# Prompt dilated-attention schedule and the dense-to-decode hand-over of gate units

A Trainium2 kernel in raw Bass, reviewed for correctness before it was run.

## The reference

~~~python
import math
import jax, jax.numpy as jnp
from jax import lax
import numpy as np
D_MODEL = 2048
BATCH = 1
SEQ = 256
DEPTH = 1
DEC_BATCH = 8
DEC_SEQ = 8
PAST_LEN = 2048
PAGE_SIZE = 128
HEAD_DIM = 128
H_FOX = 8
DIL_PAIRS = ((128, 1), (512, 4), (2048, 16))
N_GROUPS = 3
H_PER_GROUP = 4
H_DIL = N_GROUPS * H_PER_GROUP
N_BUCKETS = 32
MAX_DISTANCE = 2048
D_FF = -(-(8 * D_MODEL) // (3 * 256)) * 256
D_FOX = H_FOX * HEAD_DIM
D_DIL = H_DIL * HEAD_DIM
D_DIL_OUT = H_PER_GROUP * HEAD_DIM
IN_SPLITS = (D_FOX, 2 * D_FOX, 3 * D_FOX, 3 * D_FOX + H_FOX, 3 * D_FOX + H_FOX + D_DIL, 3 * D_FOX + H_FOX + 2 * D_DIL)
D_IN = 3 * D_FOX + H_FOX + 3 * D_DIL
Q_BLOCK = 128
ATTN_SCALE = HEAD_DIM ** -0.5
RMS_EPS = 1e-6
NEG_INF = -1e30
FORGET_BIAS_INIT = 7.0
kernel_name = 'fox_dilated_hybrid_step'
def rmsnorm(x, g):
    xf = x.astype(jnp.float32)
    y = xf * lax.rsqrt(jnp.mean(xf * xf, axis=-1, keepdims=True) + RMS_EPS)
    return (y * g.astype(jnp.float32)).astype(x.dtype)
def t5_bucket(dist):
    max_exact = N_BUCKETS // 2
    d_f = jnp.maximum(dist, 1).astype(jnp.float32)
    large = max_exact + (jnp.log(d_f / max_exact) / math.log(MAX_DISTANCE / max_exact) * (N_BUCKETS - max_exact)).astype(jnp.int32)
    return jnp.where(dist < max_exact, dist, jnp.minimum(large, N_BUCKETS - 1))
def swiglu(h, w_gate_up, w_down):
    gu = jnp.einsum('bsd,df->bsf', h, w_gate_up)
    g, u = jnp.split(gu, 2, axis=-1)
    return jnp.einsum('bsf,fd->bsd', jax.nn.silu(g) * u, w_down)
def project_in(h, w_in, b_forget):
    B, S, _ = h.shape
    proj = jnp.einsum('bsd,de->bse', h, w_in)
    q_f, k_f, v_f, f_logit, q_d, k_d, v_d = jnp.split(proj, IN_SPLITS, axis=-1)
    fox = lambda t: t.reshape(B, S, H_FOX, HEAD_DIM)
    dil = lambda t: t.reshape(B, S, N_GROUPS, H_PER_GROUP, HEAD_DIM)
    log_f = jax.nn.log_sigmoid((f_logit + b_forget).astype(jnp.float32))
    return fox(q_f), fox(k_f), fox(v_f), log_f, dil(q_d), dil(k_d), dil(v_d)
def fox_attend(q, k, v, bias_q, bias_k, q_pos, k_pos):
    s = jnp.einsum('bqhd,bshd->bhqs', q, k).astype(jnp.float32) * ATTN_SCALE
    s = s + jnp.transpose(bias_q, (0, 2, 1))[:, :, :, None] + jnp.transpose(bias_k, (0, 2, 1))[:, :, None, :]
    causal = k_pos[None, :] <= q_pos[:, None]
    s = jnp.where(causal[None, None], s, NEG_INF)
    p = jax.nn.softmax(s, axis=-1)
    return jnp.einsum('bhqs,bshd->bqhd', p.astype(v.dtype), v)
def fox_prompt(q, k, v, log_f):
    B, S = q.shape[:2]
    n_blk = S // Q_BLOCK
    c = jnp.cumsum(log_f, axis=1)
    k_pos = jnp.arange(S, dtype=jnp.int32)
    q_blocks = q.reshape(B, n_blk, Q_BLOCK, H_FOX, HEAD_DIM).swapaxes(0, 1)
    c_blocks = c.reshape(B, n_blk, Q_BLOCK, H_FOX).swapaxes(0, 1)
    starts = jnp.arange(n_blk, dtype=jnp.int32) * Q_BLOCK
    def body(args):
        q_blk, c_blk, start = args
        q_pos = start + jnp.arange(Q_BLOCK, dtype=jnp.int32)
        return fox_attend(q_blk, k, v, c_blk, -c, q_pos, k_pos)
    o = lax.map(body, (q_blocks, c_blocks, starts))
    return o.swapaxes(0, 1).reshape(B, S, H_FOX, HEAD_DIM)
def fox_sample(q, k_new, v_new, log_f_new, cache_k, cache_v, cache_logf, page_table):
    B, T = q.shape[:2]
    past_k = cache_k[page_table].reshape(B, -1, H_FOX, HEAD_DIM)
    past_v = cache_v[page_table].reshape(B, -1, H_FOX, HEAD_DIM)
    past_lf = cache_logf[page_table].reshape(B, -1, H_FOX).astype(jnp.float32)
    P = past_k.shape[1]
    k_all = jnp.concatenate([past_k, k_new.astype(past_k.dtype)], axis=1)
    v_all = jnp.concatenate([past_v, v_new.astype(past_v.dtype)], axis=1)
    g_new = jnp.cumsum(log_f_new, axis=1)
    past_suffix = jnp.flip(jnp.cumsum(jnp.flip(past_lf, axis=1), axis=1), axis=1) - past_lf
    bias_k = jnp.concatenate([past_suffix, -g_new], axis=1)
    q_pos = P + jnp.arange(T, dtype=jnp.int32)
    k_pos = jnp.arange(P + T, dtype=jnp.int32)
    return fox_attend(q, k_all, v_all, g_new, bias_k, q_pos, k_pos)
def dilated_group_attend(q, k_all, v_all, q_idx, window, dil, table_g):
    n_steps = window // dil + 1
    steps = jnp.arange(n_steps, dtype=jnp.int32)
    idx = q_idx[:, None] - steps[None, :] * dil
    valid = idx >= 0
    idx_c = jnp.maximum(idx, 0)
    kg = k_all[:, idx_c]
    vg = v_all[:, idx_c]
    rel = table_g[t5_bucket(steps * dil)]
    s = jnp.einsum('bqhd,bqnhd->bhqn', q, kg).astype(jnp.float32) * ATTN_SCALE
    s = s + rel.astype(jnp.float32).T[None, :, None, :]
    s = jnp.where(valid[None, None], s, NEG_INF)
    lse = jax.nn.logsumexp(s, axis=-1)
    p = jnp.exp(s - lse[..., None])
    o = jnp.einsum('bhqn,bqnhd->bqhd', p.astype(vg.dtype), vg)
    return o, jnp.transpose(lse, (0, 2, 1))
def combine_groups(outs, lses):
    w = jax.nn.softmax(jnp.stack(lses, axis=0), axis=0)
    o = jnp.stack(outs, axis=0)
    return jnp.einsum('gbqh,gbqhd->bqhd', w.astype(o.dtype), o)
def group_tables(rel_bias_table):
    return [rel_bias_table[:, g * H_PER_GROUP:(g + 1) * H_PER_GROUP] for g in range(N_GROUPS)]
def dilated_prompt(q_d, k_d, v_d, rel_bias_table):
    B, S = q_d.shape[:2]
    n_blk = S // Q_BLOCK
    tables = group_tables(rel_bias_table)
    k_groups = [k_d[:, :, g] for g in range(N_GROUPS)]
    v_groups = [v_d[:, :, g] for g in range(N_GROUPS)]
    q_blocks = q_d.reshape(B, n_blk, Q_BLOCK, N_GROUPS, H_PER_GROUP, HEAD_DIM).swapaxes(0, 1)
    starts = jnp.arange(n_blk, dtype=jnp.int32) * Q_BLOCK
    def body(args):
        q_blk, start = args
        q_idx = start + jnp.arange(Q_BLOCK, dtype=jnp.int32)
        outs, lses = [], []
        for g, (window, dil) in enumerate(DIL_PAIRS):
            o, l = dilated_group_attend(q_blk[:, :, g], k_groups[g], v_groups[g], q_idx, window, dil, tables[g])
            outs.append(o)
            lses.append(l)
        return combine_groups(outs, lses)
    o = lax.map(body, (q_blocks, starts))
    return o.swapaxes(0, 1).reshape(B, S, H_PER_GROUP, HEAD_DIM)
def dilated_sample(q_d, k_alls, v_alls, buf_lens, rel_bias_table):
    T = q_d.shape[1]
    tables = group_tables(rel_bias_table)
    outs, lses = [], []
    for g, (window, dil) in enumerate(DIL_PAIRS):
        q_idx = buf_lens[g] + jnp.arange(T, dtype=jnp.int32)
        o, l = dilated_group_attend(q_d[:, :, g], k_alls[g], v_alls[g], q_idx, window, dil, tables[g])
        outs.append(o)
        lses.append(l)
    return combine_groups(outs, lses)
def merge_out(h, o_fox, o_dil, w_gate, b_gate, w_o_fox, w_o_dil, w_out):
    B, S, _ = h.shape
    gates = jax.nn.sigmoid(jnp.einsum('bsd,de->bse', h, w_gate) + b_gate)
    g_fox, g_dil = jnp.split(gates, 2, axis=-1)
    y_fox = jnp.einsum('bse,ed->bsd', o_fox.reshape(B, S, D_FOX), w_o_fox)
    y_dil = jnp.einsum('bse,ed->bsd', o_dil.reshape(B, S, D_DIL_OUT), w_o_dil)
    return jnp.einsum('bse,ed->bsd', g_fox * y_fox + g_dil * y_dil, w_out)
def mixer_prompt(h, rel_bias_table, w_in, b_forget, w_gate, b_gate, w_o_fox, w_o_dil, w_out):
    q_f, k_f, v_f, log_f, q_d, k_d, v_d = project_in(h, w_in, b_forget)
    o_fox = fox_prompt(q_f, k_f, v_f, log_f)
    o_dil = dilated_prompt(q_d, k_d, v_d, rel_bias_table)
    y = merge_out(h, o_fox, o_dil, w_gate, b_gate, w_o_fox, w_o_dil, w_out)
    S = h.shape[1]
    win_rows = []
    for g, (window, _) in enumerate(DIL_PAIRS):
        keep = min(window, S)
        win_rows.append(k_d[:, S - keep:, g])
        win_rows.append(v_d[:, S - keep:, g])
    return y, (k_f, v_f, log_f), win_rows
def mixer_sample(h, cache_k, cache_v, cache_logf, page_table, win_k, win_v, rel_bias_table,
                 w_in, b_forget, w_gate, b_gate, w_o_fox, w_o_dil, w_out):
    q_f, k_f, v_f, log_f, q_d, k_d, v_d = project_in(h, w_in, b_forget)
    o_fox = fox_sample(q_f, k_f, v_f, log_f, cache_k, cache_v, cache_logf, page_table)
    k_alls = [jnp.concatenate([win_k[g], k_d[:, :, g].astype(win_k[g].dtype)], axis=1) for g in range(N_GROUPS)]
    v_alls = [jnp.concatenate([win_v[g], v_d[:, :, g].astype(win_v[g].dtype)], axis=1) for g in range(N_GROUPS)]
    buf_lens = [win_k[g].shape[1] for g in range(N_GROUPS)]
    o_dil = dilated_sample(q_d, k_alls, v_alls, buf_lens, rel_bias_table)
    y = merge_out(h, o_fox, o_dil, w_gate, b_gate, w_o_fox, w_o_dil, w_out)
    win_rows = []
    for g in range(N_GROUPS):
        win_rows.append(k_alls[g][:, -buf_lens[g]:])
        win_rows.append(v_alls[g][:, -buf_lens[g]:])
    return y, (k_f, v_f, log_f), win_rows
def finish_layer(x, m, g_post_mix, g_pre_ffn, g_post_ffn, w_gate_up, w_down):
    x = x + rmsnorm(m, g_post_mix)
    return x + rmsnorm(swiglu(rmsnorm(x, g_pre_ffn), w_gate_up, w_down), g_post_ffn)
def stack_layers(rows, i):
    return jnp.stack([r[i] for r in rows], axis=0)
def setup_inputs(seed: int = 0) -> dict:
    key = jax.random.key(seed)
    ks = jax.random.split(key, 32)
    f32 = jnp.float32
    n_pages = PAST_LEN // PAGE_SIZE
    n_used = DEC_BATCH * n_pages
    n_phys = n_used + max(1, n_used // 4)
    def nrm(k, shape, scale):
        return jax.random.normal(k, shape, f32) * scale
    win_lens = [min(w, PAST_LEN) for (w, _) in DIL_PAIRS]
    page_table = jax.random.permutation(ks[5], n_phys)[:n_used].reshape(DEC_BATCH, n_pages).astype(jnp.int32)
    return {
        'x_prompt': nrm(ks[0], (BATCH, SEQ, D_MODEL), 1.0),
        'x_sample': nrm(ks[1], (DEC_BATCH, DEC_SEQ, D_MODEL), 1.0),
        'cache_fox_k': nrm(ks[2], (DEPTH, n_phys, PAGE_SIZE, H_FOX, HEAD_DIM), 1.0),
        'cache_fox_v': nrm(ks[3], (DEPTH, n_phys, PAGE_SIZE, H_FOX, HEAD_DIM), 1.0),
        'cache_fox_logf': jax.nn.log_sigmoid(FORGET_BIAS_INIT + nrm(ks[4], (DEPTH, n_phys, PAGE_SIZE, H_FOX), 1.0)),
        'page_table': page_table,
        'cache_win1_k': nrm(ks[6], (DEPTH, DEC_BATCH, win_lens[0], H_PER_GROUP, HEAD_DIM), 1.0),
        'cache_win1_v': nrm(ks[7], (DEPTH, DEC_BATCH, win_lens[0], H_PER_GROUP, HEAD_DIM), 1.0),
        'cache_win2_k': nrm(ks[8], (DEPTH, DEC_BATCH, win_lens[1], H_PER_GROUP, HEAD_DIM), 1.0),
        'cache_win2_v': nrm(ks[9], (DEPTH, DEC_BATCH, win_lens[1], H_PER_GROUP, HEAD_DIM), 1.0),
        'cache_win3_k': nrm(ks[10], (DEPTH, DEC_BATCH, win_lens[2], H_PER_GROUP, HEAD_DIM), 1.0),
        'cache_win3_v': nrm(ks[11], (DEPTH, DEC_BATCH, win_lens[2], H_PER_GROUP, HEAD_DIM), 1.0),
        'rel_bias_table': nrm(ks[12], (N_BUCKETS, H_DIL), 0.5),
        'norm_pre_mix': 1.0 + nrm(ks[13], (DEPTH, D_MODEL), 0.1),
        'norm_post_mix': 1.0 + nrm(ks[14], (DEPTH, D_MODEL), 0.1),
        'norm_pre_ffn': 1.0 + nrm(ks[15], (DEPTH, D_MODEL), 0.1),
        'norm_post_ffn': 1.0 + nrm(ks[16], (DEPTH, D_MODEL), 0.1),
        'w_in': nrm(ks[17], (DEPTH, D_MODEL, D_IN), D_MODEL ** -0.5),
        'b_forget': FORGET_BIAS_INIT + nrm(ks[18], (DEPTH, H_FOX), 0.5),
        'w_gate': nrm(ks[19], (DEPTH, D_MODEL, 2 * D_MODEL), D_MODEL ** -0.5),
        'b_gate': nrm(ks[20], (DEPTH, 2 * D_MODEL), 0.1),
        'w_o_fox': nrm(ks[21], (DEPTH, D_FOX, D_MODEL), D_FOX ** -0.5),
        'w_o_dil': nrm(ks[22], (DEPTH, D_DIL_OUT, D_MODEL), D_DIL_OUT ** -0.5),
        'w_out': nrm(ks[23], (DEPTH, D_MODEL, D_MODEL), D_MODEL ** -0.5),
        'w_gate_up': nrm(ks[24], (DEPTH, D_MODEL, 2 * D_FF), D_MODEL ** -0.5),
        'w_down': nrm(ks[25], (DEPTH, D_FF, D_MODEL), D_FF ** -0.5),
    }
def reference(x_prompt, x_sample, cache_fox_k, cache_fox_v, cache_fox_logf, page_table,
              cache_win1_k, cache_win1_v, cache_win2_k, cache_win2_v, cache_win3_k, cache_win3_v,
              rel_bias_table, norm_pre_mix, norm_post_mix, norm_pre_ffn, norm_post_ffn,
              w_in, b_forget, w_gate, b_gate, w_o_fox, w_o_dil, w_out, w_gate_up, w_down):
    xp, xs = x_prompt, x_sample
    fox_p_rows, fox_s_rows, win_p_rows, win_s_rows = [], [], [], []
    for l in range(DEPTH):
        mix_w = (w_in[l], b_forget[l], w_gate[l], b_gate[l], w_o_fox[l], w_o_dil[l], w_out[l])
        ffn_w = (norm_post_mix[l], norm_pre_ffn[l], norm_post_ffn[l], w_gate_up[l], w_down[l])
        m_p, fox_p, win_p = mixer_prompt(rmsnorm(xp, norm_pre_mix[l]), rel_bias_table, *mix_w)
        xp = finish_layer(xp, m_p, *ffn_w)
        m_s, fox_s, win_s = mixer_sample(
            rmsnorm(xs, norm_pre_mix[l]), cache_fox_k[l], cache_fox_v[l], cache_fox_logf[l], page_table,
            [cache_win1_k[l], cache_win2_k[l], cache_win3_k[l]],
            [cache_win1_v[l], cache_win2_v[l], cache_win3_v[l]],
            rel_bias_table, *mix_w)
        xs = finish_layer(xs, m_s, *ffn_w)
        fox_p_rows.append(fox_p)
        fox_s_rows.append(fox_s)
        win_p_rows.append(win_p)
        win_s_rows.append(win_s)
    return (xp, xs,
            stack_layers(fox_p_rows, 0), stack_layers(fox_p_rows, 1), stack_layers(fox_p_rows, 2),
            stack_layers(fox_s_rows, 0), stack_layers(fox_s_rows, 1), stack_layers(fox_s_rows, 2),
            stack_layers(win_p_rows, 0), stack_layers(win_p_rows, 1), stack_layers(win_p_rows, 2),
            stack_layers(win_p_rows, 3), stack_layers(win_p_rows, 4), stack_layers(win_p_rows, 5),
            stack_layers(win_s_rows, 0), stack_layers(win_s_rows, 1), stack_layers(win_s_rows, 2),
            stack_layers(win_s_rows, 3), stack_layers(win_s_rows, 4), stack_layers(win_s_rows, 5))
_drawn_inputs = setup_inputs
def setup_inputs(seed=0):
    import zlib
    import numpy as np
    out = dict(_drawn_inputs(seed))
    spreads = {}
    factors = {'cache_fox_logf': 6.176}
    for name, (base, spread) in spreads.items():
        noise = np.random.default_rng([zlib.crc32(name.encode()), seed]).standard_normal(out[name].shape)
        drawn = base * np.exp(spread * noise) if base else spread * noise
        out[name] = __import__('jax').numpy.asarray(drawn.astype(out[name].dtype))
    for name, factor in factors.items():
        out[name] = (out[name] * factor).astype(out[name].dtype)
    return out
~~~

## The kernel before

This version passed the check below.

Parts that the change does not touch are left out, as marked.

~~~python
from contextlib import ExitStack
import numpy as np
import concourse.bass as bass
from concourse import mybir
F32 = mybir.dt.float32
F32R = mybir.dt.float32r
U32 = mybir.dt.uint32
I32 = mybir.dt.int32
ALU = mybir.AluOpType
ACT = mybir.ActivationFunctionType
AX = mybir.AxisListType.X
P = 128
DM = 2048
KT = DM // P
SEQ, DB, DT = 256, 8, 8
NS = DB * DT
T = SEQ + NS
HD = 128
HF, HG, NG = 8, 4, 3
HDIL = HG * NG
NB = 32
DFF = 5632
FB = DFF // P
KQ = 11
PAST, PAGE = 2048, 128
NPG = PAST // PAGE
DIL = ((128, 1), (512, 4), (2048, 16))
SCALE = HD ** -0.5
EPS = 1e-6
NEG = -1e30
KO = HF + HG
NQ = HF + HDIL
KPG = NPG + 1 + 2 + 4
U_FQ, U_FK, U_FV = 0, 8, 16
U_DQ, U_DK, U_DV = 24, 36, 48
U_GATE = 60
U_O = U_GATE + 2 * KT
U_OUT = U_O + KT
U_UP = U_OUT + KT
U_DOWN = U_UP + 2 * FB
U_END = U_DOWN + 4 * KT
C_ID, C_REV, C_UP, C_LOW, C_CAUSAL, C_UPB, C_TRI, C_SEL, C_HSEL, C_MSK, C_END = 0, 128, 256, 384, 512, 640, 704, 832, 864, 992, 1000
# ... lines 43 to 65 left out
def bucket_picks():
    s = np.zeros((NB + 1, NG, DT, P + NS), np.float32)
    r = np.zeros((NB + 1, NG, 384), np.float32)
    for g, (window, dil) in enumerate(DIL):
        for q in range(DT):
            step = P + q // dil - np.arange(P)
# ... lines 72 to 82 left out
SPICK = NG * DT * (P + NS)
NPICK = SPICK + NG * 384
# ... lines 85 to 101 left out
def build(nc, I, O, scratch):
    with ExitStack() as ctx:
        sem_names = []
        def sem(name):
            sem_names.append(name)
            return ctx.enter_context(nc.semaphore(name))
# ... lines 108 to 164 left out
        f_pt = sb("f_pt", [P, 384], F32, M0 + 49664)
        d_prs = [sb(f"d_pr{n}", [P, NG, 384], F32, at_) for n, at_ in enumerate((M0 + 35840, X0))]
        d_pts = [sb(f"d_pt{n}", [P, NG, 384], F32, at_ + 4608) for n, at_ in enumerate((M0 + 35840, X0))]
        d_hs = [sb(f"d_h{n}", [P, 2, NG, SEQ], F32, at_ + 9216) for n, at_ in enumerate((M0 + 35840, X0))]
        rev = sb("rev", [P, P], F32, Y0 + 12672)
        Z = X0
        KRING, VRING = 3, 4
# ... lines 172 to 223 left out
        y_nat = sb("y_nat", [P, 3, DM], F32, M0 + 69120)
        ps = ctx.enter_context(nc.psum_tensor("ps", [P, 8, 512], F32))
        in_id, in_cols, in_pick, in_lf = sem("in_id"), sem("in_cols"), sem("in_pick"), sem("in_lf")
        in_x = [sem(f"in_x{t}") for t in range(3)]
        x_sq, x_dg, x_bc, drel_z, lfT_ok = [sem(x) for x in ("x_sq", "x_dg", "x_bc", "drel_z", "lfT_ok")]
        f_tr, sbd_st, drel_ld = sem("f_tr"), sem("sbd_st"), sem("drel_ld")
        neg_row = sem("neg_row")
        cols_t, cols_ok = sem("cols_t"), sem("cols_ok")
        x_tr, x_evd, x_eva = sem("x_tr"), sem("x_evd"), sem("x_eva")
        bias_mm, bias_ev, rvec_st, hank_st = sem("bias_mm"), sem("bias_ev"), sem("rvec_st"), sem("hank_st")
        ss_mm, rms_d, rms_a = sem("ss_mm"), sem("rms_d"), sem("rms_a")
        nrm_ready, nrm_hi, nrm_done = sem("nrm_ready"), sem("nrm_hi"), sem("nrm_done")
        xT_spill = sem("xT_spill")
        wf_h, wf_l, f_mm, lf_z, lf_exp, lf_ok, out_lf = [sem(x) for x in (
            "wf_h", "wf_l", "f_mm", "lf_z", "lf_exp", "lf_ok", "out_lf")]
        raw_ld = [sem("raw_ld0"), sem("raw_ld1")]
        hi_done, lo_done = sem("hi_done"), sem("lo_done")
        unit_done = sem("unit_done")
        acc_free = sem("acc_free")
        nat_t, nat_ev = sem("nat_t"), sem("nat_ev")
        k_out = [sem("k_out0"), sem("k_out1")]
        v_out = sem("v_out")
        vchain = sem("vchain")
        pa_pre, pa_cum, pa_free = sem("pa_pre"), sem("pa_cum"), sem("pa_free")
        pa_s, pa_m, pa_e, pa_p, pa_t, pa_c, pa_o = [sem(f"pa_{x}") for x in "smeptco"]
        pd_c, pd_free = sem("pd_c"), sem("pd_free")
        pd_h = [sem("pd_h0"), sem("pd_h1")]
        pd_s, pd_m, pd_e, pd_p, pd_t, pd_pc, pd_o = [sem(f"pd_{x}") for x in ("s", "m", "e", "p", "t", "pc", "o")]
        tab_ld, lfp_ld, lft_t, lft_ok, tot_ok, suf_mm, fbx_mm, fbx_ok, fb_st = [sem(x) for x in (
            "tab_ld", "lfp_ld", "lft_t", "lft_ok", "tot_ok", "suf_mm", "fbx_mm", "fbx_ok", "fb_st")]
        rel_mm, pre_ok, zero_sb, zero_ps = [sem(x) for x in ("rel_mm", "pre_ok", "zero_sb", "zero_ps")]
        k_ld = [sem(f"k_ld{i}") for i in range(KRING)]
        v_ld = [sem(f"v_ld{i}") for i in range(VRING)]
        fb_ld, vn_ld = sem("fb_ld"), sem("vn_ld")
        tr_a, tr_b, ke_a, ke_b = sem("tr_a"), sem("tr_b"), sem("ke_a"), sem("ke_b")
        qf_ok, qd_ok, sc_done, fnew_sc, f_ev, d_ev = [sem(x) for x in ("qf_ok", "qd_ok", "sc_done", "fnew_sc", "f_ev", "d_ev")]
        f_max, d_max, f_exp, d_exp, fr_ok, dp_ok = [sem(x) for x in ("f_max", "d_max", "f_exp", "d_exp", "fr_ok", "dp_ok")]
        pf_tr, pf_ev, pd_tr, pd_ev = sem("pf_tr"), sem("pf_ev"), sem("pd_tr"), sem("pd_ev")
        pv_done, nv_f, nv_d, of_ok, od_ok, o_tr, o_ev = [sem(x) for x in ("pv_done", "nv_f", "nv_d", "of_ok", "od_ok", "o_tr", "o_ev")]
        tick_ok = sem("tick_ok")
        g_st = [sem("g_st0"), sem("g_st1")]
        g_ld = [sem(f"g_ld{i}") for i in range(4)]
        g_half, os_h, o_sp = [sem(x) for x in ("g_half", "os_h", "o_sp")]
        sq_done, sq_added, res_d, res_p, up_hi, up_lo, x1_sq, x1_q4, x1_mm, x1_sum, gr_ok, rr_ok = [sem(x) for x in (
            "sq_done", "sq_added", "res_d", "res_p", "up_hi", "up_lo", "x1_sq", "x1_q4", "x1_mm", "x1_sum", "gr_ok", "rr_ok")]
        res_n = sem("res_n")
        y_g = sem("y_g")
        xT_ld, x1_st, sg_done, q_h, q_l, x1_ld = [sem(x) for x in ("xT_ld", "x1_st", "sg_done", "q_h", "q_l", "x1_ld")]
        y_tr, y_evd, y_eva, y_out, win_out = sem("y_tr"), sem("y_evd"), sem("y_eva"), sem("y_out"), sem("win_out")
        w_in, w_gate, w_out = I["w_in"][0], I["w_gate"][0], I["w_out"][0]
        w_up, w_down = I["w_gate_up"][0], I["w_down"][0]
        def kblocks(w):
            return w.rearrange("(k p) n -> p k n", p=P)
        fbd = nc.dram_tensor("scratch_fb", (HF, DT, DB, PAST), F32, kind="Internal").ap()
        sbd = nc.dram_tensor("scratch_bias", (NG, HG, DT, P + DT), F32, kind="Internal").ap()
        gsc = nc.dram_tensor("scratch_gates", (2 * KT, P, T), F32, kind="Internal").ap()
        U_DEC = U_GATE + 6
        STEPS = KPG + 1
        GATE_UNITS = (2, 3, 3, 3, 4, 3, 3, 3, 1)
        def pair_of(u):
            n = u - U_DQ
            return n // 18, n % 18 // 6, n % 6 // 2, n % 2
        def kv_of(u):
            if u < U_DQ:
                return u - U_FK if u >= U_FK else None
            if u >= U_GATE or pair_of(u)[1] == 0:
                return None
            return 2 * HF + 12 * pair_of(u)[0] + (u - U_DQ) % 18 - 6
        def raw_slot(p):
            return 0 if U_DEC // 2 <= p < U_O // 2 else p % 2
        def panel_pieces(p):
            return 4 if U_DEC // 2 < p < U_O // 2 else 2
        def panel_landed(p):
            return 16 * sum(panel_pieces(i) for i in range(p + 1) if raw_slot(i) == raw_slot(p))
        def panel_before(p):
            return max([i for i in range(p) if raw_slot(i) == raw_slot(p)], default=-1)
        FOX_AT, DIL_AT = 50, (88, 94, 119, 125)
        def fox_head(t, after):
            h, off = divmod(t - FOX_AT - after, 4)
            return h if off == 0 and 0 <= h < HF else None
        def dil_piece(t):
            for h, t0 in enumerate(DIL_AT):
                if t0 <= t < t0 + 6:
                    return h, t - t0
            return None, None
        def gate_work(q, n):
            u0, units = U_DEC + sum(GATE_UNITS[:q]), GATE_UNITS[q]
            steps = range(KT * units * n // STEPS, KT * units * (n + 1) // STEPS)
            return [(u0 + m // KT, m % KT) for m in steps]
        GATE_DONE = [STEPS * q + n for q in range(DB + 1) for n in range(STEPS) for _, k in gate_work(q, n) if k == KT - 1]
        def gates_done(q, n, late):
            return [U_DEC + m for m, step_ in enumerate(GATE_DONE) if step_ + 1 + late == STEPS * q + n]
        def splits_due(q, n, late):
            return [U_DEC + m + 2 for m, step_ in enumerate(GATE_DONE) if step_ + (4, 1)[m % 2] + late == STEPS * q + n]
        def piece_due(p, j):
            m = 2 * p - U_DEC - 2
            return min((GATE_DONE[m - 1] if m else -1) + 2 + 2 * j, GATE_DONE[m] + 1)
        HALVES = (slice(0, 6), slice(6, KQ))
        def hid_part(kq, n):
            return slice(KQ * kq + HALVES[n].start, KQ * kq + HALVES[n].stop)
        def wait_pos(eng, s, value):
            if not isinstance(value, int) or value > 0:
                eng.wait_ge(s, value)
        def loads_before(b, s, ring):
            return 16 * ((b * KPG + s) // ring + 1)
        def narrow(b, s):
            return b * (KPG - 1) + (s if s <= NPG else s - 1)
        GROUP_SC = (1, 2, 3, 4, 5, 6, 7, 8, 10, 12, 14, 15)
        def scored_before(b, g):
            old = b * 12 + g - 2
            return old // 12 * 15 + GROUP_SC[old % 12]
        def residues(s):
            if s == NPG:
                return [(0, 0, 0, 0)]
            if s <= NPG + 2:
                return [(r, 1, (s - NPG - 1) * 2 + r, 1 + (s - NPG - 1) * 2 + r) for r in range(2)]
            return [(r, 2, (s - NPG - 3) * 2 + r, 5 + (s - NPG - 3) * 2 + r) for r in range(2)]
        def strided(t, offset, dims):
            a = t[:]
            return bass.AP(a.tensor, a.offset + offset, [list(a.ap[0])] + [list(d) for d in dims])
        X1_AFTER = (8, 10, 12, 13)
        Y_BANKS = (4, 5, 6, 0, 1, 2, 3)
        Q_CHUNKS = ((0, 3), (3, 6), (6, 8))
        def evicted(m):
            return 3 * (m // 4) + {0: 1, 2: 2, 3: 3}[m % 4]
        block = ctx.enter_context(nc.Block())
        @block.sync
        def _(sp):
            sp.dma_start(ident[:], I["shape_consts"][:, C_ID:C_ID + P]).then_inc(in_id, 16)
            xp = I["x_prompt"][0].rearrange("(t p) d -> p t d", p=P)
            xs = I["x_sample"].rearrange("b t d -> (b t) d")
            sp.dma_start(x_nat[:, 0, :], xp[:, 0, :]).then_inc(in_x[0], 16)
            sp.dma_start(x_nat[:, 1, :], xp[:, 1, :]).then_inc(in_x[1], 16)
            sp.dma_start(x_nat[0:NS, 2, :], xs).then_inc(in_x[2], 16)
            for n, name in enumerate(("norm_pre_mix", "norm_post_mix", "norm_pre_ffn", "norm_post_ffn")):
                sp.dma_start(colraw[16 * n:16 * n + 16, :],
                             I[name][0].rearrange("(k p) -> k p", p=P)).then_inc(in_cols, 16)
            sp.dma_start(colraw[64:96, :], I["b_gate"][0].rearrange("(k p) -> k p", p=P)).then_inc(in_cols, 16)
            def load_panel(slot, free, parts):
                wait_pos(sp, lo_done, free)
                for k0, src in parts:
# ... lines 365 to 372 left out
            def store_gates(u0, u1):
                for u in range(max(u0, U_GATE), u1):
                    sp.wait_ge(acc_free, u + 3)
                    sp.dma_start(gsc[u - U_GATE], gst[:, u % 2, :]).then_inc(g_st[u % 2], 16)
            stored = U_GATE
            for p in range(U_O // 2):
                if p < U_DQ // 2:
                    w, c = w_in, 256 * p
                elif p < U_GATE // 2:
                    hp, kind, g, _ = pair_of(2 * p)
                    w, c = w_in, 3 * HF * HD + HF + HDIL * HD * kind + (HG * g + 2 * hp) * HD
                else:
                    w, c = w_gate, 256 * (p - U_GATE // 2)
                due = 2 * p - (4 if p < U_DEC // 2 else 2)
                store_gates(stored, due)
                stored = max(stored, due)
# ... lines 389 to 431 left out
        def _(pool):
# ... lines 433 to 564 left out
            pool.wait_ge(v_out, 16 * 9)
            pool.wait_ge(lo_done, U_DEC)
            pool.wait_ge(zero_sb, 1)
            def load_values(b, s):
# ... lines 569 to 626 left out
            def copy_piece(b, g, x, n, rows):
# ... lines 628 to 630 left out
                pool.dma_start(dst.rearrange("o (p n) -> (o p) n", p=P), src.rearrange("o (p n) -> (o p) n", p=P)).then_inc(win_out, 16)
            pieces = [(g, x, n, (w - DT) // (1, 2, 8)[g]) for g, (w, _) in enumerate(DIL) for n in range((1, 2, 8)[g]) for x in "kv"]
            n_win = DB * len(pieces)
            pool.memset(tick[:], 0.0).then_inc(tick_ok, 1)
            pool.wait_ge(tick_ok, 1)
            def copy_windows(b, quarters=0):
                for m, (g, x, n, rows) in enumerate(pieces):
                    unit = m * 18 // len(pieces)
                    if m % 3 == 1 and m // 3 < quarters:
# ... lines 640 to 650 left out
            copy_windows(DB - 1, 4)
            for g, (window, _) in enumerate(DIL):
                for x in "kv":
                    dst = O[f"win{g + 1}_{x}_sample"][0].rearrange("b w h d -> b w (h d)")[:, window - DT:window, :]
# ... lines 655 to 659 left out
        def _(pe):
# ... lines 661 to 734 left out
            def decode_setup(u):
                if u == 1:
# ... lines 737 to 743 left out
                    mm.then_inc(bias_mm, 1)
                    for c, (q0, q1) in enumerate(Q_CHUNKS):
                        for g in range(NG):
                            mm = pe.matmul(ps[32 * g:32 * g + HG, 5 + c, 0:(P + DT) * (q1 - q0)], tables[:, HG * g:HG * g + HG],
# ... lines 748 to 766 left out
                    pe.matmul(ps[0:8, 6, 0:P], lf[:, 0, :], upper[:], start=True, stop=True)
                    pe.matmul(ps[0:8, 6, P:SEQ], lf[:, 0, :], ones[:], start=True, stop=False)
                    pe.matmul(ps[0:8, 6, P:SEQ], lf[:, 1, :], upper[:], start=False, stop=True).then_inc(pa_cum, 1)
                    pe.matmul(ps[0:HF, 7, 0:NS], lf[0:NS, 2, :], upb[:], start=True, stop=True).then_inc(pa_cum, 1)
                elif u == 8:
                    pe.wait_ge(pa_pre, 1)
                    pe.wait_ge(tab_ld, 112)
                    pe.matmul(ps[:, 5, 0:NS], hsel[:], gT[:], start=True, stop=True).then_inc(rel_mm, 1)
                elif u == 10:
                    pe.wait_ge(lfp_ld, 16)
                    by_head = lfp[:].rearrange("p (t h) -> p h t", h=HF)
                    for h in range(HF):
                        mm = pe.transpose(ps[:, 6 + h // 4, P * (h % 4):P * (h % 4) + P], by_head[:, h, :], ident[:])
                    mm.then_inc(lft_t, 1)
                elif u == 12:
                    pe.wait_ge(tot_ok, 1)
                    pe.wait_ge(pre_ok, 1)
                    pe.matmul(ps[:, 4, 0:HF], tri[:], tot[:, 0, :], start=True, stop=True).then_inc(suf_mm, 1)
                elif u == 14:
                    pe.wait_ge(lft_ok, 2)
                    for h in range(HF):
                        mm = pe.matmul(ps[:, 6 + h // 4, P * (h % 4):P * (h % 4) + P], lft[:, h, :], low[:], start=True, stop=True)
                    mm.then_inc(fbx_mm, 1)
            def fox_prompt(t):
                h = fox_head(t, 0)
                if h is not None:
                    pe.wait_ge(acc_free, U_FV + 2)
                    pe.wait_ge(fbx_ok, 1)
                    queries, keys = foxT[:, h, :], foxT[:, HF + h, :]
                    pe.matmul(ps[:, 4, 0:P], queries[:, 0:P], keys[:, 0:P], start=True, stop=False, **mmx)
                    pe.matmul(ps[:, 4, 0:P], negsel[:, h, :], cTs[:, 0:P], start=False, stop=False, **mmx)
                    pe.matmul(ps[:, 4, 0:P], ident[:], causal[:], start=False, stop=False, **mmx)
                    pe.matmul(ps[:, 4, P:384], queries[:, P:SEQ], keys, start=False, stop=False, **mmx)
                    pe.matmul(ps[:, 4, P:384], negsel[:, h, :], cTs[:], start=False, stop=False, **mmx)
                    pe.matmul(ps[:, 4, SEQ:384], ident[:], causal[:], start=False, stop=True, **mmx).then_inc(pa_s, 1)
                h = fox_head(t, 3)
                if h is not None:
                    pe.wait_ge(pa_p, h * 2 + 2)
                    for j in range(3):
                        mm = pe.transpose(ps[:, 5, P * j:P * j + P], f_pr[:, P * j:P * j + P], ident[:])
                    mm.then_inc(pa_t, 1)
                h = fox_head(t, 5)
                if h is not None:
                    pe.wait_ge(pa_c, h + 1)
                    pe.wait_ge(nat_ev, HF + h + 1)
                    wait_pos(pe, pa_free, h)
                    pe.matmul(ps[:, 7, 0:SEQ], foxV[:, 0, h, :], f_pt[:, 0:SEQ], start=True, stop=False, **mmx)
                    pe.matmul(ps[:, 7, P:SEQ], foxV[:, 1, h, :], f_pt[:, SEQ:384], start=False, stop=True, **mmx).then_inc(pa_o, 1)
            def dil_prompt(t):
                h, stage = dil_piece(t)
                if h is None:
                    return
                hp, e = divmod(h, 2)
                if stage == 0:
                    pe.wait_ge(pd_c, 16)
                    pe.wait_ge(pd_h[h % 2], 16 * (h // 2) + 16)
                    pe.wait_ge(acc_free, U_DQ + 18 * hp + 12 + 2)
                    for g in range(NG):
                        queries, keys = dT[hp][:, 2 * g + e, :], dT[hp][:, 6 + 2 * g + e, :]
                        pe.matmul(ps[:, 4 + g, 0:P], queries[:, 0:P], keys[:, 0:P], start=True, stop=False, **mmx)
                        pe.matmul(ps[:, 4 + g, 0:P], rev[:], d_hs[hp][:, e, g, P:SEQ], start=False, stop=False, **mmx)
                        pe.matmul(ps[:, 4 + g, P:384], queries[:, P:SEQ], keys, start=False, stop=False, **mmx)
                        mm = pe.matmul(ps[:, 4 + g, P:384], rev[:], d_hs[hp][:, e, g, :], start=False, stop=True, **mmx)
                    mm.then_inc(pd_s, 1)
                elif stage == 3:
                    pe.wait_ge(pd_p, h * 2 + 2)
                    for g in range(NG):
                        for j in range(3):
                            mm = pe.transpose(ps[:, 4 + g, P * j:P * j + P], d_prs[hp][:, g, P * j:P * j + P], ident[:])
                    mm.then_inc(pd_t, 1)
                elif stage == 5:
                    pe.wait_ge(pd_pc, h + 1)
                    pe.wait_ge(nat_ev, 2 * HF + 12 * hp + 12)
                    wait_pos(pe, pd_free, h)
                    for g in range(NG):
                        v = dV[hp][:, :, 2 * g + e, :]
                        pe.matmul(ps[:, 7, 0:SEQ], v[:, 0, :], d_pts[hp][:, g, 0:SEQ], start=(g == 0), stop=False, **mmx)
                        mm = pe.matmul(ps[:, 7, P:SEQ], v[:, 1, :], d_pts[hp][:, g, SEQ:384], start=False, stop=(g == NG - 1), **mmx)
                    mm.then_inc(pd_o, 1)
            first_units()
            decode_setup(1)
            for u in range(2, U_DEC):
                dense(u, 0, KT // 2)
                fox_prompt(2 * u)
                dil_prompt(2 * u)
                dense(u, KT // 2, KT)
                if u >= 2 and kv_of(u - 2) is not None:
                    turn(u - 2)
                decode_setup(u)
                fox_prompt(2 * u + 1)
                dil_prompt(2 * u + 1)
            def gate_part(q, n):
                for u, k in gate_work(q, n):
                    if k == 0:
                        pe.wait_ge(lo_done, u + 1)
                        pe.wait_ge(acc_free, u + 1)
                    acc = ps[:, u % 2, 0:T]
                    pe.matmul(acc, w_hi[:, u % 2, k, :], act_hi[:, k, :], start=(k == 0), stop=False)
                    pe.matmul(acc, w_hi[:, u % 2, k, :], act_lo[:, k, :], start=False, stop=False)
                    mm = pe.matmul(acc, w_lo[:, u % 2, k, :], act_hi[:, k, :], start=False, stop=(k == KT - 1))
                    if k == KT - 1:
                        mm.then_inc(unit_done, 1)
            def transposes(b, s):
                n = b * KPG + s
                pe.wait_ge(k_ld[n % KRING], loads_before(b, s, KRING))
                wait_pos(pe, ke_a, n)
                for j in range(4):
                    mm = pe.transpose(ps[:, 2, P * j:P * j + P], kraw[:, n % KRING, P * j:P * j + P], ident[:])
                mm.then_inc(tr_a, 1)
                if s != NPG:
                    wait_pos(pe, ke_b, narrow(b, s))
                    for j in range(4):
                        mm = pe.transpose(ps[:, 3, P * j:P * j + P], kraw[:, n % KRING, P * (4 + j):P * (5 + j)], ident[:])
# ... lines 880 to 1110 left out
        def _(act):
# ... lines 1112 to 1126 left out
            act.wait_ge(neg_row, 2)
            act.activation(stat[0:1, 15:16], ones[0:1, 0:1], ACT.Sqrt)
            for t in range(3):
                rows = P if t < 2 else NS
                act.wait_ge(in_x[t], 16)
                act.activation(junk[t][0:rows, :], x_nat[0:rows, t, :], ACT.Square, accum_out=stat[0:rows, 8 + t:9 + t]).then_inc(x_sq, 1)
                act.wait_ge(x_tr, 4 * t + 2)
                act.activation(xT0[:, 4:8, t * P:t * P + rows], ps[:, 1, 0:4 * rows].rearrange("p (k r) -> p k r", k=4),
                               ACT.Copy).then_inc(x_eva, 1)
            act.wait_ge(rms_d, 1)
            act.activation(stat[:, 8:11], stat[:, 8:11], ACT.Sqrt).then_inc(rms_a, 1)
            def first_high(q):
                act.wait_ge(nrm_ready, q + 1)
                act.activation(act_hi[:, 4 * q:4 * q + 4, :], ntmp[:, q % 2], ACT.Copy).then_inc(nrm_hi, 1)
            split_hi(0, 0, 32)
            first_high(0)
            split_hi(1, 0, 32)
            for q in range(1, 4):
                first_high(q)
            def nat_rows(u):
                kvn, c = kv_of(u), u % 2
                tiles = ps[:, 2 + c, 0:SEQ].rearrange("p (t d) -> p t d", t=2)
                if u < U_DQ:
                    to_k, panel, v_all, h, hs = u < U_FV, (u - U_FK) // 2, foxV, u - U_FV, u - U_FV
                else:
                    hp, kind, g, e = pair_of(u)
                    to_k, panel, v_all, h, hs = kind == 1, 4 + NG * hp + g, dV[hp], 2 * g + e, HF + HG * g + 2 * hp + e
                act.wait_ge(nat_t, kvn + 3)
                if to_k:
                    slot = panel % 2
                    if c == 0:
                        wait_pos(act, k_out[slot], 32 * (panel // 2))
                    act.activation(k_stage[:, slot, 0:2, P * c:P * c + P], tiles, ACT.Copy)
                    act.activation(k_stage[0:NS, slot, 2, P * c:P * c + P], ps[0:NS, 2 + c, SEQ:384], ACT.Copy).then_inc(nat_ev, 1)
                else:
                    act.activation(v_all[:, :, h, :], tiles, ACT.Copy)
                    act.activation(sV[:, hs, :], ps[0:NS, 2 + c, SEQ:384], ACT.Copy).then_inc(nat_ev, 1)
            def fox_prompt(t):
                h = fox_head(t, 0)
                if h is not None:
                    act.wait_ge(pa_m, h * 2 + 2)
                    act.activation(f_pr[:, 0:P], ps[:, 4, 0:P], ACT.Exp, bias=stat[:, 0:1], accum_out=stat[:, 2:3]).then_inc(pa_e, 1)
                    act.activation(f_pr[:, P:384], ps[:, 4, P:384], ACT.Exp, bias=stat[:, 1:2], accum_out=stat[:, 3:4]).then_inc(pa_e, 1)
                h = fox_head(t, 3)
                if h is not None:
                    act.wait_ge(pa_t, h + 1)
                    act.activation(f_pt[:], ps[:, 5, 0:384], ACT.Copy).then_inc(pa_c, 1)
            def dil_prompt(t):
                h, stage = dil_piece(t)
                if stage == 0:
                    act.wait_ge(pd_m, h * 2 + 2)
                    d_pr = d_prs[h // 2]
                    act.activation(d_pr[:, :, 0:P], ps[:, 4:4 + NG, 0:P], ACT.Exp, bias=stat[:, 0:1], accum_out=stat[:, 2:3]).then_inc(pd_e, 1)
                    act.activation(d_pr[:, :, P:384], ps[:, 4:4 + NG, P:384], ACT.Exp, bias=stat[:, 1:2], accum_out=stat[:, 3:4]).then_inc(pd_e, 1)
                elif stage == 3:
                    act.wait_ge(pd_t, h + 1)
                    act.activation(d_pts[h // 2][:], ps[:, 4:4 + NG, 0:384], ACT.Copy).then_inc(pd_pc, 1)
            act.wait_ge(xT_spill, 16)
            def gate_out(u):
                act.wait_ge(unit_done, u + 1)
                wait_pos(act, g_st[u % 2], 16 * ((u - U_GATE) // 2))
                act.activation(gst[:, u % 2, :], ps[:, u % 2, 0:T], ACT.Sigmoid,
                               bias=cols[:, 64 + u - U_GATE:65 + u - U_GATE]).then_inc(acc_free, 1)
            def gate_split(u, late):
                if not late:
                    act.wait_ge(raw_ld[0], panel_landed(u // 2))
                ks = slice(8, KT if u < U_O else KO) if late else slice(0, 8)
                act.activation(w_hi[:, u % 2, ks, :], raw[:, 0, ks, P * (u % 2):P * (u % 2) + P], ACT.Copy).then_inc(hi_done if late else g_half, 1)
            def gates_after(q, n):
                for u in gates_done(q, n, 0):
                    gate_out(u)
                for late in range(2):
                    for u in splits_due(q, n, late):
                        gate_split(u, late)
            for u in range(U_DEC):
                fox_prompt(2 * u)
                dil_prompt(2 * u)
                act.wait_ge(unit_done, u + 1)
                if u >= U_GATE:
                    act.wait_ge(out_lf, 32)
                    gate_out(u)
                split_hi((u + 2) % 2, raw_slot((u + 2) // 2), panel_landed((u + 2) // 2))
                if u >= 2 and kv_of(u - 2) is not None:
                    nat_rows(u - 2)
                if u == 1:
                    act.wait_ge(in_lf, 80)
                    act.activation(wf_hi[:], wf[:], ACT.Copy).then_inc(wf_h, 1)
                if u == 4:
                    act.wait_ge(lf_z, 1)
                    act.activation(lfw[:, 2, :], lfw[:, 1, :], ACT.Exp, scale=-1.0).then_inc(lf_exp, 1)
                fox_prompt(2 * u + 1)
                dil_prompt(2 * u + 1)
            def keys_a(b, s):
                n = b * KPG + s
                act.wait_ge(tr_a, n + 1)
                if s % 2 == 0 and b * 12 + s // 2 >= 2:
                    act.wait_ge(sc_done, scored_before(b, s // 2))
                act.activation(kT[:, s // 2 % 2, 0:4, P * (s % 2):P * (s % 2) + P], ps[:, 2, :].rearrange("p (h t) -> p h t", h=4),
                               ACT.Copy).then_inc(ke_a, 1)
            def fox_exp(b, part):
                m = fm[:, b % 2, :]
                x = fs[:, 0:1024] if part == 0 else fs[:, 1024:]
                if part == 0:
                    act.wait_ge(f_max, b + 1)
                act.activation(x, x, ACT.Exp, bias=m[:, 9:10], accum_out=m[:, 10 + part:11 + part]).then_inc(f_exp, 1)
            def fox_probs(b, r):
                act.wait_ge(pf_tr, 4 * b + r + 1)
                rows = ps[:, 4, :].rearrange("p (s j c) -> p s j c", s=4, j=4)[:, :, :, 0:16]
                act.activation(pt[:, 4 * r:4 * r + 4, :].rearrange("p s (j c) -> p s j c", j=4), rows, ACT.Copy).then_inc(pf_ev, 1)
            def dil_probs(b):
                act.wait_ge(pd_tr, 2 * b + 1)
                cols_of_g = lambda g: ps[:, 5, P * g:P * g + P].rearrange("p (h c) -> p h c", h=HG)[:, :, 0:DT]
                act.activation(strided(pg, 0, [[DT, HG], [1, DT]]), cols_of_g(0), ACT.Copy)
# ... lines 1240 to 1328 left out
            def part_hi(kq, n):
                act.activation((a_hi if kq % 2 else q_hi)[:, HALVES[n], :], hid[:, hid_part(kq, n), :], ACT.Copy).then_inc(q_h, 1)
            for n, (t0, t1) in enumerate(((1, 8), (8, 10), (10, FB // 2))):
                with act.Fori(t0, t1) as i:
                    for k in range(4):
                        step(i * 4 + (U_UP + k), k, i * 32 + loads(U_UP))
# ... lines 1335 to 1380 left out
        def _(dve):
# ... lines 1382 to 1484 left out
            def decode_setup(u):
                if u == 1:
                    dve.wait_ge(bias_mm, 1)
                    for g in range(NG):
                        dve.tensor_copy(rvec[32 * g:32 * g + HG, :], ps[32 * g:32 * g + HG, 4, 0:384]).then_inc(bias_ev, 1)
                    for c, (q0, q1) in enumerate(Q_CHUNKS):
                        dve.wait_ge(bias_mm, c + 2)
                        for g in range(NG):
# ... lines 1493 to 1528 left out
            def normalise(parts, per_key):
                link(dve.reciprocal(stat[:, 4:6], stat[:, 2:4]))
                for n, x in enumerate(parts):
                    dve.tensor_scalar(x, x, stat[:, 4 + n:5 + n], None, ALU.mult).then_inc(per_key, 1)
            def fox_prompt(t):
# ... lines 1534 to 1546 left out
            def dil_prompt(t):
                h, stage = dil_piece(t)
                if stage == 0:
                    dve.wait_ge(pd_s, h + 1)
                    for n, part in enumerate((slice(0, P), slice(P, 384))):
                        dve.tensor_reduce(stat[:, n:n + 1], ps[:, 4:4 + NG, part], mybir.AxisListType.XY, ALU.max, negate=True).then_inc(pd_m, 1)
                elif stage == 1:
                    dve.wait_ge(pd_e, h * 2 + 2)
                    normalise((d_prs[h // 2][:, :, 0:P], d_prs[h // 2][:, :, P:384]), pd_p)
                elif stage == 5:
                    dve.wait_ge(pd_o, h + 1)
                    dve.tensor_copy(o32[:, HF + h, 0:SEQ], ps[:, 7, 0:SEQ]).then_inc(pd_free, 1)
            for u in range(U_DEC):
                fox_prompt(2 * u)
                dil_prompt(2 * u)
# ... lines 1562 to 1565 left out
                if u == 0:
                    dve.wait_ge(xT_spill, 16)
                if u < U_GATE:
                    take_unit(u)
                decode_setup(u)
# ... lines 1571 to 1573 left out
            def gate_split(u, late):
                dve.wait_ge(hi_done, u + 1) if late else dve.wait_ge(g_half, u - U_DEC - 1)
                ks = slice(8, KT if u < U_O else KO) if late else slice(0, 8)
                ins = dve.tensor_tensor(w_lo[:, u % 2, ks, :], raw[:, 0, ks, P * (u % 2):P * (u % 2) + P],
# ... lines 1578 to 1773 left out
            up_trip(0)
            for n, (t0, t1) in enumerate(((1, 8), (8, 10), (10, FB // 2))):
                with dve.Fori(t0, t1) as i:
                    ch.enter(i, 2)
                    ch.base -= 2 * t0
                    up_trip(i)
                ch.base += 2 * t0
                ch.leave(t1 - t0)
                if n == 0:
                    dve.wait_ge(x1_st, 16)
# ... lines 1784 to 1830 left out
_INS = ['x_prompt', 'x_sample', 'cache_fox_k', 'cache_fox_v', 'cache_fox_logf', 'page_table',
# ... lines 1832 to 1834 left out
_OUTS = ([('y_prompt', (1, SEQ, DM)), ('y_sample', (DB, DT, DM)),
          ('fox_k_prompt', (1, 1, SEQ, HF, HD)), ('fox_v_prompt', (1, 1, SEQ, HF, HD)), ('fox_logf_prompt', (1, 1, SEQ, HF)),
          ('fox_k_sample', (1, DB, DT, HF, HD)), ('fox_v_sample', (1, DB, DT, HF, HD)), ('fox_logf_sample', (1, DB, DT, HF))]
         + [(f'win{g + 1}_{x}_prompt', (1, 1, min(w, SEQ), HG, HD)) for g, (w, _) in enumerate(DIL) for x in 'kv']
         + [(f'win{g + 1}_{x}_sample', (1, DB, w, HG, HD)) for g, (w, _) in enumerate(DIL) for x in 'kv'])
_SCRATCH = {'xT': (KT, P, T), 'x1T': (KT, P, T), 'rvec': (HG, NG, 384),
            'hankel': (HG, P, NG, SEQ), 'kd': (NS, HDIL * HD), 'vd': (NS, HDIL * HD)}
def kernel(**inputs):
# ... lines 1843 to 1846 left out
    for name in _INS + ['shape_consts', 'bucket_picks']:
# ... lines 1848 to 1850 left out
        ins[name] = nc.dram_tensor(f"in_{name}", a.shape, mybir.dt.from_np(a.dtype), kind="ExternalInput").ap()
    for name, shape in _OUTS:
        outs[name] = nc.dram_tensor(f"out_{name}", shape, F32, kind="ExternalOutput").ap()
    for name, shape in _SCRATCH.items():
        scratch[name] = nc.dram_tensor(f"scratch_{name}", shape, F32, kind="Internal").ap()
# ... lines 1856 to 1859 left out
~~~

## The change

The change ends the dense prompt phase two units earlier (`U_DEC = U_GATE + 4`) and computes those two gate units during the first decode trip instead, so `GATE_UNITS[0]` grows from 2 to 4. To fit the shorter phase, each dilated head gets its own list of stage times. Heads 2 and 3 can then do scores and softmax early, while their value products wait for the last value rows. Two new waits protect the PSUM score banks and the transposed-probability buffer, because the stages of heads 2 and 3 now interleave.

~~~diff
--- before.py
+++ after.py
@@ -276,11 +276,11 @@
             return w.rearrange("(k p) n -> p k n", p=P)
         fbd = nc.dram_tensor("scratch_fb", (HF, DT, DB, PAST), F32, kind="Internal").ap()
         sbd = nc.dram_tensor("scratch_bias", (NG, HG, DT, P + DT), F32, kind="Internal").ap()
         gsc = nc.dram_tensor("scratch_gates", (2 * KT, P, T), F32, kind="Internal").ap()
-        U_DEC = U_GATE + 6
+        U_DEC = U_GATE + 4
         STEPS = KPG + 1
-        GATE_UNITS = (2, 3, 3, 3, 4, 3, 3, 3, 1)
+        GATE_UNITS = (4, 3, 3, 3, 4, 3, 3, 3, 1)
         def pair_of(u):
             n = u - U_DQ
             return n // 18, n % 18 // 6, n % 6 // 2, n % 2
         def kv_of(u):
@@ -296,17 +296,16 @@
         def panel_landed(p):
             return 16 * sum(panel_pieces(i) for i in range(p + 1) if raw_slot(i) == raw_slot(p))
         def panel_before(p):
             return max([i for i in range(p) if raw_slot(i) == raw_slot(p)], default=-1)
-        FOX_AT, DIL_AT = 50, (88, 94, 119, 125)
+        FOX_AT = 50
+        DIL_AT = ((88, 89, 91, 93), (94, 95, 97, 99), (112, 113, 115, 124), (118, 119, 125, 127))
+        DIL_PIECES = {t: (h, stage) for h, at_ in enumerate(DIL_AT) for t, stage in zip(at_, (0, 1, 3, 5))}
         def fox_head(t, after):
             h, off = divmod(t - FOX_AT - after, 4)
             return h if off == 0 and 0 <= h < HF else None
         def dil_piece(t):
-            for h, t0 in enumerate(DIL_AT):
-                if t0 <= t < t0 + 6:
-                    return h, t - t0
-            return None, None
+            return DIL_PIECES.get(t, (None, None))
         def gate_work(q, n):
             u0, units = U_DEC + sum(GATE_UNITS[:q]), GATE_UNITS[q]
             steps = range(KT * units * n // STEPS, KT * units * (n + 1) // STEPS)
             return [(u0 + m // KT, m % KT) for m in steps]
@@ -819,8 +818,9 @@
                 hp, e = divmod(h, 2)
                 if stage == 0:
                     pe.wait_ge(pd_c, 16)
                     pe.wait_ge(pd_h[h % 2], 16 * (h // 2) + 16)
+                    wait_pos(pe, pd_pc, h)
                     pe.wait_ge(acc_free, U_DQ + 18 * hp + 12 + 2)
                     for g in range(NG):
                         queries, keys = dT[hp][:, 2 * g + e, :], dT[hp][:, 6 + 2 * g + e, :]
                         pe.matmul(ps[:, 4 + g, 0:P], queries[:, 0:P], keys[:, 0:P], start=True, stop=False, **mmx)
@@ -1179,8 +1179,9 @@
                     act.activation(d_pr[:, :, 0:P], ps[:, 4:4 + NG, 0:P], ACT.Exp, bias=stat[:, 0:1], accum_out=stat[:, 2:3]).then_inc(pd_e, 1)
                     act.activation(d_pr[:, :, P:384], ps[:, 4:4 + NG, P:384], ACT.Exp, bias=stat[:, 1:2], accum_out=stat[:, 3:4]).then_inc(pd_e, 1)
                 elif stage == 3:
                     act.wait_ge(pd_t, h + 1)
+                    wait_pos(act, pd_o, h)
                     act.activation(d_pts[h // 2][:], ps[:, 4:4 + NG, 0:384], ACT.Copy).then_inc(pd_pc, 1)
             act.wait_ge(xT_spill, 16)
             def gate_out(u):
                 act.wait_ge(unit_done, u + 1)
~~~

## The check

The check is the build for the chip, then a run in the instruction-level simulator with its race detector on. The run must end, and the outputs must be finite and agree with the reference within bounds. The ways it can end:

A. it passes
B. a data race: two accesses to the same memory (SBUF, PSUM or DRAM) that nothing orders, a PSUM bank conflict among them
C. a semaphore race: a wait that different increments can meet, or an increment or clear that is not ordered with a wait and can change what the wait sees
D. deadlock or hang: instructions wait on each other for ever, whether the build finds the cycle, the simulator stops, or the run times out
E. NaN or inf turns up in an output or on the way
F. wrong values: finite, but they differ from the reference by more than the check allows
G. a read of memory that was never written or still holds another tile's data, or an access out of bounds
H. the build refuses the kernel: no space, an operand or instruction that the hardware rules do not allow, or a check of the builder such as low-precision accumulation
I. the chip stops the program with an error

## The review, before the run

**Stage coverage.** The loops now run u up to 63, so t ends at 127. The last entry of `DIL_AT` is 127, head 3 stage 5, so every stage still runs. Each semaphore is still raised in head order: scores at 112 and 118, transposes at 115 and 125, products at 124 and 127. Waits of the form `h + 1` and `h * 2 + 2` keep their meaning.

**Banks 4 to 6.** Head 3's scores (118) now come before head 2's product (124), so the old ordering through stage 5 is lost. `wait_pos(pe, pd_pc, h)` replaces it: PE waits for `pd_pc` 3, raised by ScalarE at 115. Head 3's transposes wait for `pd_p` 8, which follows the Exp reads. The first score matmul in each bank has `start=True`; as the Trainium skill's PSUM page says, that clears the written-bits of the whole bank, so old transposes cannot leak in.

**`d_prs[1]`.** Head 3's Exp follows `pd_m`, `pd_s` 4 and so head 2's transposes in PE order. Safe.

**`d_pts[1]`.** Head 2's data lives from 115 to 124, and ScalarE overwrites it at 125. `wait_pos(act, pd_o, h)` needs 3, raised by head 2's product at 124. Safe and reachable.

**Bank 7 and `stat`.** Head 3's product waits for `pd_free` 3. The `stat` columns are recycled through `pd_m`, `pd_e` and `pd_p` in program order.

**Inputs at the earlier times.** Head 2 at t=112 (u=56) needs `acc_free` 56, meaning unit 53, the last K of pair 1. DVE took it at u=53. The product at 124 needs `nat_ev` 40: unit 59's rows are written at u=61, t=122 to 123. No cycle.

**Gate units.** 64 + 27 = 91 equals the old 66 + 25. From q=1 on, every trip handles the same units as before (68 upward), with the same parity of m. Only q=0 is new: `GATE_DONE` = 5, 11, 17, 23.
- Panel 33 pieces fall due at steps 1, 3, 5, 6; unit 66 splits at 9 and 10 and is needed at 12.
- Unit 67 splits at 12 and 13 and is needed at 18.
- Panel 34 pieces fall due at 13, 15, 17, 18; unit 68 splits at 21 and 22 and is needed at 24.

This is the six-step cadence that q=4 already used.

**Panels.** Panel 32 takes slot 0 with two pieces; panel 33 onward takes four. `panel_landed` sums the same rule. Slot 1's last panel is 31 (units 62, 63), so Pool's `wait_ge(lo_done, U_DEC)`, now 64, still covers its final split.

**Gate stores.** At p=32, SP stores units 60 and 61 before loading panel 32, waiting for `acc_free` 64. ScalarE reaches that at u=61 and needs the panel only at u=62. No deadlock.

**Least trusted place.** It is the hand-over into decode.
- Head 3's product formerly preceded the second half of `dense(65)`, so `unit_done` 66 implied it. At 127 it follows the last dense half, so `unit_done` 64 says nothing about reads of `d_pts[1]` or `dV[1]`.
- `lo_done` 64 also precedes `nat_rows(59)` in ScalarE order.
- Visible consumers survive: `keys_a` waits for `tr_a`, raised by PE after 127, and DVE itself waits for `pd_o` 4. Pool first waits for `v_out` 144, whose last store should follow the final value rows.
- SP's earlier waits (`lo_done` 62) still follow DVE's `pd_s` 4 at 118, so `dT[1]` and `d_hs[1]` are free.
- The old `lo_done` 66 did not cover head 3's tail (128 to 130) either, so overlays on those buffers already needed their own wait.

The issue point of the `d_hs[1]` load is not shown. It would deadlock only if it sat behind a wait for something that comes after PE's wait at t=112, such as a later value row.

**Numerics.** Arithmetic is unchanged; the gate matmuls use the same three-term split.

A 70%, B 13%, C 2%, D 8%, E 1%, F 2%, G 2%, H 1%, I 1%.

Forecast: A.

## The result

The version failed with a semaphore race.

~~~text
SemaphoreRace: Activation (I-18598) increments semaphore 144:acc_free from 62 to 63 and is not ordered after PE (I-9259)'s wait for it >= 62, which can be met by DVE (I-20727) (incremented it to 62) and also by this update: on hardware the wait may pass after either.
~~~

## The repair

A later version passed the same check. Against the failing version:

~~~diff
--- before.py
+++ after.py
@@ -292,19 +292,19 @@
         def raw_slot(p):
             return 0 if U_DEC // 2 <= p < U_O // 2 else p % 2
         def panel_pieces(p):
             return 4 if U_DEC // 2 < p < U_O // 2 else 2
         def panel_landed(p):
             return 16 * sum(panel_pieces(i) for i in range(p + 1) if raw_slot(i) == raw_slot(p))
         def panel_before(p):
             return max([i for i in range(p) if raw_slot(i) == raw_slot(p)], default=-1)
         FOX_AT = 50
-        DIL_AT = ((88, 89, 91, 93), (94, 95, 97, 99), (112, 113, 115, 124), (118, 119, 125, 127))
+        DIL_AT = ((88, 89, 91, 93), (94, 95, 97, 99), (112, 113, 115, 124), (119, 120, 125, 127))
         DIL_PIECES = {t: (h, stage) for h, at_ in enumerate(DIL_AT) for t, stage in zip(at_, (0, 1, 3, 5))}
         def fox_head(t, after):
             h, off = divmod(t - FOX_AT - after, 4)
             return h if off == 0 and 0 <= h < HF else None
         def dil_piece(t):
             return DIL_PIECES.get(t, (None, None))
         def gate_work(q, n):
             u0, units = U_DEC + sum(GATE_UNITS[:q]), GATE_UNITS[q]
             steps = range(KT * units * n // STEPS, KT * units * (n + 1) // STEPS)
~~~

## Why

**The counter.** `acc_free` counts accumulators taken out of PSUM. `store_gates` needs unit u to be out and waits for `u + 3`. The gate matmuls of unit u need unit u - 2 out of bank `u % 2` and wait for `u + 1`. So 62 means unit 59 is out, and 63 means unit 60 is out.

Two engines raise it in the prompt phase. DVE takes projection units (`if u < U_GATE:` then `take_unit(u)`), so unit 59 is its last. ScalarE takes gate units through `gate_out`, which ends in `.then_inc(acc_free, 1)`, so unit 60 is its first. The message's "from 62 to 63" is `gate_out(60)`, and "incremented it to 62" is DVE taking unit 59. The body of `dense` is left out. By the rule above, PE's wait for 62 belongs to unit 61, which reuses unit 59's bank, or to `turn(59)`. Both fall in PE's trip u=61 and both mean "unit 59 is out".

**Why nothing orders the two increments.** `gate_out(60)` waits for `unit_done` 61. Unit 60 uses bank 0 and, by the same rule, needs unit 58 out, not unit 59. So PE can finish unit 60, and ScalarE can evict it, while DVE has not yet taken unit 59. ScalarE's increment then makes the count 62, and PE's wait passes for the wrong unit.

**What ordered them before.** The old `DIL_AT` was `(88, 94, 119, 125)`. Head 2's stage 0 ran at t=119, the second half of u=59. DVE raised `pd_m` there, after `take_unit(59)` in its own order (its second half-step call is in lines left out; PE's and ScalarE's stand at the end of the trip). ScalarE waited for it (`act.wait_ge(pd_m, h * 2 + 2)`) before its trip u=60 and so before `gate_out(60)`. That softmax handshake was the only visible link.

The change moved head 2 to 112 and head 3 to 118. At t=118 DVE's reduction stands at the top of trip u=59, before `take_unit(59)`. At t=119 DVE now has stage 1, which waits for ScalarE, and ScalarE has nothing to wait for. The next exchange in which ScalarE waits on dilated work is at t=125, too late.

**The repair.** Head 3 becomes `(119, 120, 125, 127)`.
- The 119 is the cure. `pd_m` 8 is raised after unit 59 is taken, and ScalarE waits for it before `gate_out(60)`.
- The 120 is a companion. `DIL_PIECES` holds one stage per t, so the normalisation must leave 119.
- 125 and 127 do not change.

The order is real and does not merely silence the check: DVE's queue is in order, so seeing `pd_m` 8 implies the earlier increment. It is still incidental, since it depends on where a softmax happens to be scheduled.

`U_DEC`, `GATE_UNITS`, `wait_pos(pe, pd_pc, h)` and `wait_pos(act, pd_o, h)` stay as they were in the failing version. None of them orders the two increments.

A sturdier repair, not run, is for ScalarE to wait for `acc_free` >= `U_GATE + 2` once before its first `gate_out`. It would hold whatever `DIL_AT` says.

**Not settled.** The evidence does not show which of PE's two waits is I-9259. Nor does it show whether the simulated timing ever came near the bad order. The checker reported a missing order, not a wrong value.

## On a chip

It could, if DVE falls behind by about one dense unit and makes unit 61's low split, whose place is in lines left out, before `take_unit(59)`: PE would start unit 61 in bank 1 while DVE still has unit 59 to read there, which spoils a dilated value unit. If the accesses overlap, it is also the bank collision that the Trainium skill's PSUM page describes (status 1004, wrong reads). This rests on the code and that page; no chip run is shown, and ordinary timing may hide it.

## The review in hindsight

The miss begins beside "Each semaphore is still raised in head order: scores at 112 and 118". That is true, and it checked the moved stages against their own semaphores. It did not ask what the old exchange at t=119 had also been ordering.

The second step is "waiting for `acc_free` 64. ScalarE reaches that at u=61". Nothing contradicts its conclusion about deadlock, but it treats a count as naming a unit. It assumed, without checking, that DVE's last increment precedes ScalarE's first.

The review knew both producers: it wrote "DVE took it at u=53", and `gate_out` shows ScalarE's increment. Listing the producers of `acc_free` gives one change of engine in the prompt phase, between units 59 and 60. Asking what makes `gate_out(60)` follow `take_unit(59)` then leads to t=119 in the old `DIL_AT` and to nothing in the new one.

It did distrust the hand-over and noticed that implied orders had gone ("`unit_done` 64 says nothing about reads"). It applied that only to buffers, never to increments of a shared semaphore, and gave C 2%.

## What to carry to other kernels

When a semaphore is raised by two engines in turn, find the point where one takes over from the other and name the wait that puts the last increment of the first before the first increment of the second. A count alone does not say which engine raised it. When a schedule is moved, list every cross-engine wait that leaves its old place, and ask what else it ordered besides its own buffers. An order that exists only through an unrelated handshake can disappear when that handshake moves by a single half-step.
